# A change to a kernel

A Trainium2 kernel in Tile for eight cores. Each change is traced through the code before it is run; then its result is given, and at the end why.

## The inputs

From the reference program:

~~~python
D_MODEL = 1024
BATCH = 1
SEQ = 1024
DEPTH = 2
LRU_WIDTH = D_MODEL
LRU_BLOCKS = 8
LRU_BLOCK = LRU_WIDTH // LRU_BLOCKS
CONV_WIDTH = 4
LRU_C = 8.0
HEAD_DIM = 64
N_Q_HEADS = D_MODEL // HEAD_DIM
N_KV_HEADS = 2
GQA_GROUP = N_Q_HEADS // N_KV_HEADS
ATTN_WIDTH = N_Q_HEADS * HEAD_DIM
KV_WIDTH = N_KV_HEADS * HEAD_DIM
WINDOW = 128
REL_BUCKETS = 32
REL_MAX_DIST = 128
CHUNK = 128
GMLP_WIDTH = 2 * D_MODEL
GMLP_GROUPS = 8
GMLP_GROUP_DIM = GMLP_WIDTH // GMLP_GROUPS
EPS = 1e-6
N_EVEN = (DEPTH + 1) // 2
N_ODD = DEPTH // 2
IN_A_SPLITS = (LRU_WIDTH, LRU_WIDTH, ATTN_WIDTH, KV_WIDTH, KV_WIDTH, ATTN_WIDTH)
IN_A_WIDTH = sum(IN_A_SPLITS)
OUT_A_WIDTH = LRU_WIDTH + ATTN_WIDTH
IN_C_WIDTH = 3 * GMLP_WIDTH
kernel_name = "hybrid_rglru_swa_sink_chunked_gmlp"
~~~

The reference program's inputs, by name, type and shape, before any split over the cores:

~~~text
x: bfloat16 [1, 1024, 1024]
norm_a: bfloat16 [1, 1024]
w_in_a: bfloat16 [1, 1024, 4352]
conv_w: bfloat16 [1, 4, 1024]
conv_b: bfloat16 [1, 1024]
gate_a_w: bfloat16 [1, 8, 128, 128]
gate_a_b: bfloat16 [1, 1024]
gate_x_w: bfloat16 [1, 8, 128, 128]
gate_x_b: bfloat16 [1, 1024]
lru_lambda: bfloat16 [1, 1024]
q_norm_g: bfloat16 [1, 64]
k_norm_g: bfloat16 [1, 64]
sinks: bfloat16 [1, 16]
w_out_a: bfloat16 [1, 2048, 1024]
rel_bias: bfloat16 [32, 16]
norm_c: bfloat16 [1, 1024]
w_in_c: bfloat16 [1, 1024, 6144]
ln_v_g: bfloat16 [1, 2048]
ln_v_b: bfloat16 [1, 2048]
spatial_w: bfloat16 [1, 8, 128, 128]
spatial_b: bfloat16 [1, 8, 128]
w_out_c: bfloat16 [1, 2048, 1024]
~~~

## The kernel

This version passes the check below.

~~~python
import math
import numpy as np
import ml_dtypes
from concourse import mybir
import concourse.bass as bass
BF = mybir.dt.bfloat16
F32 = mybir.dt.float32
ALU = mybir.AluOpType
ACT = mybir.ActivationFunctionType
AX = mybir.AxisListType
EPS = 1e-6
GROUPS = [list(range(8))]
EIGHT = ("core_a", "core_b", "hbm")
def input_shard_spec():
    return {
        "conv_w": (None, None, EIGHT),
        "conv_b": (None, EIGHT),
        "gate_a_w": (None, EIGHT, None, None),
        "gate_a_b": (None, EIGHT),
        "gate_x_w": (None, EIGHT, None, None),
        "gate_x_b": (None, EIGHT),
        "lru_lambda": (None, EIGHT),
    }
def _tables():
    ident = np.eye(128, dtype=np.float32)
    anti = ident[::-1]
    causal = np.triu(np.ones((128, 128), np.float32))
    consts = np.concatenate([ident, anti, causal], 1)
    w = np.arange(384)
    dist = 255 - w
    ok = (dist >= 0) & (dist < 128)
    d = np.where(ok, dist, 0)
    df = np.maximum(d, 1).astype(np.float32)
    large = 16 + (np.log(df / np.float32(16)) / np.float32(math.log(8.0)) * 16).astype(np.int32)
    bucket = np.where(d < 16, d, np.minimum(large, 31))
    hot = np.zeros((33, 384), np.float32)
    hot[bucket[ok], w[ok]] = 1.0
    hot[32, ~ok] = 1.0
    first = np.zeros((8, 1), np.float32)
    first[0] = -1e9
    return consts.astype(ml_dtypes.bfloat16), hot.astype(ml_dtypes.bfloat16), first
def kernel(tc, ins, outs):
    nc = tc.nc
    out = outs[0]
    ins = {k: v[:] for k, v in ins.items()}
    consts_np, hot_np, first_np = _tables()
    consts_d = nc.inline_tensor(consts_np, name="tab_consts")
    hot_d = nc.inline_tensor(hot_np, name="tab_hot")
    first_d = nc.inline_tensor(first_np, name="tab_first")
    pid = nc.sync.partition_id()
    V, S, T, P = nc.vector, nc.scalar, nc.tensor, nc.gpsimd
    with tc.sbuf_pool(name="per", bufs=1) as per:
        def st(shape, dt, name):
            return per.tile(shape, dt, name=name)
        stream = []
        DATA = mybir.DependencyInfo(mybir.DependencyClass.Sync, mybir.DependencyReason.DATA)
        def load(dst, src, after=None):
            i = nc.sync.dma_start(out=dst, in_=src)
            if len(stream) >= 4:
                tc.add_manual_dep(i.ins, stream[-4].ins.name, DATA, reason="throttle")
            if after is not None:
                tc.add_manual_dep(i.ins, after.ins.name, DATA, reason="behind the gather")
            stream.append(i)
        E = mybir.EngineType
        man = tc.manual_schedule(engines={E.PE, E.DVE, E.Activation, E.Pool, E.SP})
        man.__enter__()
        x_own = st([128, 1024], BF, "x_own")
        xr = ins["x"][0]
        load(x_own[:], xr[bass.ds(pid * 128, 128), :])
        woa = [per.tile([128, 2, 1024], BF, name=f"woa{i}", tag=f"woa{i}") for i in range(8)]
        late = [2, 10, 3, 11]
        def wslot(name, i):
            return per.tile([128, 8, 512], BF, name=name, tag=f"wic{i}")
        wts = st([128, 8, 128], BF, "wts")
        bst = st([128, 8], F32, "bst")
        ncg = st([128, 8], F32, "ncg")
        ident = st([128, 384], BF, "ident")
        recvL = st([128, 8, 128], BF, "recvL")
        recvA = st([128, 8, 128], BF, "recvA")
        I128 = ident[:, 0:128]
        J128 = ident[:, 128:256]
        causT = ident[:, 256:384]
        S.dma_start(out=ident[:], in_=consts_d[:])
        pool_a_cm = tc.sbuf_pool(name="pa", bufs=1)
        pa = pool_a_cm.__enter__()
        ps_cm = tc.psum_pool(name="psa", bufs=1)
        ps = ps_cm.__enter__()
        def at(shape, dt, name, bufs=1, tag=None):
            return pa.tile(shape, dt, name=name, bufs=bufs, tag=tag or name)
        def bank(dt=F32):
            return ps.tile([128, 512 if dt == F32 else 1024], dt, name="s", tag="s", bufs=4)
        def wide():
            return ps.tile([128, 1024], F32, name="w", tag="w", bufs=2)
        hT = at([128, 8, 8, 128], BF, "hT")
        recvG = at([128, 8, 128], BF, "recvG")
        coll = tc.collective(replica_groups=GROUPS, shared_outs=[hT[:], recvL[:], recvG[:]], sems=6, stream="a")
        cc = coll.__enter__()
        w_in = ins["w_in_a"][0].rearrange("(k p) n -> p k n", p=128)
        wkv = at([128, 8, 256], BF, "wkv")
        for q in range(2):
            load(wkv[:, q * 4:q * 4 + 4, :], w_in[:, q * 4:q * 4 + 4, 3072:3328])
        x_prev = at([128, 1024], BF, "x_prev", 1, "xp")
        load(x_prev[:], xr[bass.ds(((pid + 7) % 8) * 128, 128), :])
        pm = at([128, 1], F32, "pm")
        nc.sync.dma_start(out=pm[:], in_=first_d[bass.ds(pid, 1), :].broadcast_to([128, 1]))
        wq = [wslot("wq0", 8), wslot("wq1", 0)]
        wa = at([128, 3, 8, 128], BF, "wa")
        def load_q(n, parts):
            for q in parts:
                load(wq[n][:, 2 * q:2 * q + 2], w_in[:, 2 * q:2 * q + 2, 2048 + n * 512:2560 + n * 512])
        def load_a(i, off, after=None):
            load(wa[:, i], w_in[:, :, bass.ds(pid * 128 + off, 128)], after)
        load_a(0, 0)
        load_q(0, [0])
        prm = at([128, 24], BF, "prm")
        S.dma_start(out=prm[:, 0:8], in_=ins["norm_a"][0].rearrange("(k p) -> p k", p=128))
        relb = at([33, 16], BF, "relb")
        hot = at([33, 384], BF, "hot")
        V.memset(relb[32:33, :], -1e9)
        S.dma_start(out=relb[0:32, :], in_=ins["rel_bias"])
        S.dma_start(out=hot[:], in_=hot_d[:])
        gqk = at([128, 2, 64], BF, "gqk")
        P.dma_start(out=gqk[:, 0], in_=ins["q_norm_g"].broadcast_to([128, 64]))
        P.dma_start(out=gqk[:, 1], in_=ins["k_norm_g"].broadcast_to([128, 64]))
        for i, nm in enumerate(["conv_b", "gate_a_b", "gate_x_b", "lru_lambda"]):
            P.dma_start(out=prm[:, 20 + i:21 + i], in_=ins[nm].rearrange("o p -> p o"))
        prf = at([128, 8], F32, "prf")
        epst = st([128, 3], F32, "epst")
        V.memset(epst[:, 2:3], -0.5)
        six = st([128, 1], F32, "six")
        V.memset(six[:], 1.0 / 16)
        V.memset(epst[:, 0:1], EPS)
        V.memset(epst[:, 1:2], 64 * EPS)
        V.tensor_scalar(prf[:], prm[:, 0:8], 32.0, None, ALU.mult)
        pf = bank()
        T.matmul(pf[0:16, 0:384], lhsT=relb[:], rhs=hot[:], start=True, stop=True)
        fb = at([16, 384], BF, "fb")
        V.tensor_copy(fb[:], pf[0:16, 0:384])
        fd = nc.dram_tensor("bias_rows", [16, 384], BF)
        def norm_stats(x, both):
            sq = at([128, 1024], BF, "sq", 1, "t2k")
            ssx = at([128, 2], F32, "ssx", 2)
            rsx = at([128, 1], F32, "rsx", 2)
            S.activation(sq[:, 0:512], x[:, 0:512], ACT.Square, accum_out=ssx[:, 0:1])
            if both:
                V.scalar_tensor_tensor(sq[:, 512:1024], x[:, 512:1024], 1.0, x[:, 512:1024], ALU.mult, ALU.mult, accum_out=ssx[:, 1:2])
            else:
                S.activation(sq[:, 512:1024], x[:, 512:1024], ACT.Square, accum_out=ssx[:, 1:2])
            return ssx, rsx
        def norm_pow(ssx, rsx):
            V.scalar_tensor_tensor(rsx[:], ssx[:, 0:1], 1024 * EPS, ssx[:, 1:2], ALU.add, ALU.add)
            P.tensor_tensor(rsx[:], rsx[:], epst[:, 2:3], ALU.pow)
        def norm_diag(rsx):
            rsl = at([128, 1], F32, "rsl", 2)
            dgx = at([128, 2, 128], BF, "dgx", 2)
            rhi = at([128, 1], BF, "rhi", 2)
            V.tensor_copy(rhi[:], rsx[:])
            V.tensor_scalar(dgx[:, 0, :], I128, rsx[:], None, ALU.mult)
            V.tensor_tensor(rsl[:], rsx[:], rhi[:], ALU.subtract)
            V.tensor_scalar(dgx[:, 1, :], I128, rsl[:], None, ALU.mult)
            return dgx
        def norm_mm(x, dgx, pt, q, n):
            for k in range(n):
                kk = q * n + k
                for c in range(2):
                    T.matmul(pt[:, k, :], lhsT=x[:, kk * 128:(kk + 1) * 128], rhs=dgx[:, c, :], start=(k == 0 and c == 0), stop=(k == n - 1 and c == 1))
        def norm_lo(hi, lo, pts):
            for kk in range(8):
                V.scalar_tensor_tensor(lo[:, kk, :], pts[kk], prf[:, kk:kk + 1], hi[:, kk, :], ALU.mult, ALU.subtract)
        hi_o = at([128, 8, 128], BF, "hi_o")
        lo_o = at([128, 8, 128], BF, "lo_o")
        hi_p = at([128, 8, 128], BF, "hi_p", 1, "xap")
        lo_p = at([128, 8, 128], BF, "lo_p", 1, "xbp")
        so = norm_stats(x_own, True)
        norm_pow(*so)
        sp = norm_stats(x_prev, False)
        dgo = norm_diag(so[1])
        pto = [bank()[:, 0:256].rearrange("p (k t) -> p k t", k=2) for _ in range(4)]
        for q in range(4):
            norm_mm(x_own, dgo, pto[q], q, 2)
            ks = slice(2 * q, 2 * q + 2)
            last_hi = V.tensor_tensor(hi_o[:, ks, :], pto[q], prf[:, ks].unsqueeze(2).broadcast_to([128, 2, 128]), ALU.mult)
            sl = hT[:, ks, :, :]
            inc = cc.remote_dma_broadcast_einops(sl, hi_o[:, ks, :], remote_sem=cc.sems[q], repeat="R p k t -> S p k R t")
            cc.wait_inc(cc.sems[q], inc, acquire=[sl])
            if q == 0:
                norm_pow(*sp)
        dgp = norm_diag(sp[1])
        ptp = wide()[:].rearrange("p (q k t) -> p q k t", q=2, k=4)
        for q in range(2):
            norm_mm(x_prev, dgp, ptp[:, q], q, 4)
        norm_lo(hi_o, lo_o, [pto[kk // 2][:, kk % 2] for kk in range(8)])
        for kk in range(8):
            S.activation(hi_p[:, kk, :], ptp[:, kk // 4, kk % 4], ACT.Copy, scale=prf[:, kk:kk + 1])
        norm_lo(hi_p, lo_p, [ptp[:, kk // 4, kk % 4] for kk in range(8)])
        h_own = (hi_o, lo_o)
        h_prev = (hi_p, lo_p)
        load_a(1, 1024, last_hi)
        load_q(0, [1, 2, 3])
        load_q(1, [0, 1, 2, 3])
        load_a(2, 3328)
        P.dma_start(out=fd[:], in_=fb[:])
        gw = at([128, 256], BF, "gw")
        P.dma_start(out=gw[:, 0:128], in_=ins["gate_a_w"][0, 0])
        P.dma_start(out=gw[:, 128:256], in_=ins["gate_x_w"][0, 0])
        P.dma_start(out=prm[:, 16:20], in_=ins["conv_w"][0].rearrange("w p -> p w"))
        snk = at([128, 16], BF, "snk")
        P.dma_start(out=snk[:], in_=ins["sinks"][0:1, :].broadcast_to([128, 16]))
        P.dma_start(out=prm[:, 8:16], in_=ins["norm_c"][0].rearrange("(k p) -> p k", p=128))
        bsb = at([128, 8], BF, "bsb")
        wsn = at([128, 8, 128], BF, "wsn")
        bias = at([128, 16, 256], BF, "bias")
        fap = fd[:]
        for q in range(4):
            load(bias[:, 4 * q:4 * q + 4], bass.AP(fap.tensor, q * 4 * 384, [[1, 128], [384, 4], [1, 256]]))
        def bias_mask(q):
            V.tensor_scalar(bias[:, 4 * q:4 * q + 4, 0:128], bias[:, 4 * q:4 * q + 4, 0:128], pm[:], None, ALU.add)
        w_oa = ins["w_out_a"][0].rearrange("(k p) n -> p k n", p=128)
        w_ic = ins["w_in_c"][0].rearrange("(k p) n -> p k n", p=128)
        w_oc = ins["w_out_c"][0].rearrange("(k p) n -> p k n", p=128)
        for i in range(8):
            for q in range(2):
                load(woa[i][:, q], w_oa[:, 2 * i + q])
        wic = {}
        def load_c(n):
            if n not in late:
                t = wslot(f"wic{n}", n)
                wic[n] = [t[:, 0:4, :], t[:, 4:8, :]]
            for q in range(4):
                load(wic[n][q // 2][:, (q % 2) * 2:(q % 2) * 2 + 2], w_ic[:, 2 * q:2 * q + 2, n * 512:(n + 1) * 512])
        prl = at([128, 16], F32, "prl")
        s2 = at([128, 1], F32, "s2")
        ns2 = at([128, 1], F32, "ns2")
        l1 = at([128, 1], F32, "l1")
        l2 = at([128, 1], F32, "l2")
        hba = at([128, 2], F32, "hba")
        gf = at([128, 64], F32, "gf")
        nsnk = at([128, 16], F32, "nsnk")
        snkf = at([128, 16], F32, "snkf")
        dg = at([128, 4, 128], BF, "dg")
        def derive_1():
            V.tensor_copy(prl[:, 12:16], prm[:, 20:24])
            V.scalar_tensor_tensor(gf[:], gqk[:, 0], 8.0, gqk[:, 1], ALU.mult, ALU.mult)
            lam = prl[:, 15:16]
            V.tensor_scalar(l1[:], lam, -1.0, None, ALU.mult)
            V.tensor_tensor(l2[:], l1[:], lam, ALU.min)
            V.tensor_scalar(hba[:], prl[:, 13:15], 0.5, None, ALU.mult)
            S.activation(l2[:], l2[:], ACT.Exp)
            S.activation(l2[:], l2[:], ACT.Ln, bias=1.0)
        def derive_2():
            V.scalar_tensor_tensor(s2[:], l1[:], 0.0, l2[:], ALU.max, ALU.add)
            V.tensor_scalar(ns2[:], s2[:], -8.0, None, ALU.mult)
            V.tensor_scalar(s2[:], s2[:], -4.0, None, ALU.mult)
            V.tensor_copy(prl[:, 0:12], prm[:, 8:20])
            V.tensor_scalar(nsnk[:], snk[:], -1.0, None, ALU.mult)
            V.tensor_copy(snkf[:], snk[:])
            V.tensor_copy(ncg[:], prl[:, 0:8])
            for k in range(4):
                V.tensor_scalar(dg[:, k, :], I128, prl[:, 8 + k:9 + k], None, ALU.mult)
        kT = at([128, 2, 2, 256], BF, "kT")
        vt = at([128, 2, 2, 72], BF, "vt")
        V.memset(vt[:, :, :, 64:65], 2.0)
        def inv_norm(src, heads):
            w = heads * 64
            sqk = at([128, 512], F32, "sqk", 1, "t2k")
            ss = at([128, 8], F32, "ss", 2)
            S.activation(sqk[:, 0:w], src, ACT.Square)
            V.tensor_reduce(ss[:, 0:heads], sqk[:, 0:w].rearrange("p (a b) -> p a b", a=heads), AX.X, ALU.add)
            V.tensor_scalar(ss[:, 0:heads], ss[:, 0:heads], 64 * EPS, None, ALU.add)
            P.tensor_tensor(ss[:, 0:heads], ss[:, 0:heads], epst[:, 2:3].broadcast_to([128, heads]), ALU.pow)
            return ss[:, 0:heads].unsqueeze(2).broadcast_to([128, heads, 64])
        def keys_mm(h):
            hi, lo = h
            pk = bank()
            for k in range(8):
                T.matmul(pk[:, 0:256], lhsT=hi[:, k, :], rhs=wkv[:, k, :], start=(k == 0), stop=False)
            for k in range(8):
                T.matmul(pk[:, 0:128], lhsT=lo[:, k, :], rhs=wkv[:, k, 0:128], start=False, stop=(k == 7))
            return pk
        def keys_norm(pk, slot):
            rs = inv_norm(pk[:, 0:128], 2)
            S.copy(vt[:, slot, :, 0:64], pk[:, 128:256].rearrange("p (g d) -> p g d", g=2))
            k32 = at([128, 2, 64], F32, "k32", 2)
            kg = at([128, 2, 64], F32, "kg", 2)
            khl = at([128, 2, 2, 2, 64], BF, "khl", 2)
            V.tensor_tensor(kg[:], pk[:, 0:128].rearrange("p (g d) -> p g d", g=2), gf[:].unsqueeze(1).broadcast_to([128, 2, 64]), ALU.mult)
            V.tensor_tensor(k32[:], kg[:], rs, ALU.mult)
            V.tensor_copy(khl[:, :, 0, :, :], k32[:].unsqueeze(2).broadcast_to([128, 2, 2, 64]))
            V.tensor_tensor(khl[:, :, 1, :, :], k32[:].unsqueeze(2).broadcast_to([128, 2, 2, 64]), khl[:, :, 0, :, :], ALU.subtract)
            return khl
        def keys_t(khl, slot):
            pt = bank(BF)
            for g in range(2):
                for c in range(2):
                    T.transpose(pt[:, (g * 2 + c) * 128:(g * 2 + c + 1) * 128], khl[:, g, c].rearrange("p a b -> p (a b)"), I128)
            V.tensor_copy(kT[:, :, :, slot * 128:(slot + 1) * 128], pt[:, 0:512].rearrange("p (g c t) -> p g c t", g=2, c=2))
        qT = [at([128, 8, 128], BF, f"qT{n}") for n in range(2)]
        def queries(n):
            hi, lo = h_own
            pq = bank()
            for c, h in enumerate((hi, lo)):
                for k in range(8):
                    T.matmul(pq[:], lhsT=h[:, k, :], rhs=wq[n][:, k, :], start=(k == 0 and c == 0), stop=(k == 7 and c == 1))
            return pq
        def queries_scale(pq, rs):
            q32 = at([128, 8, 64], F32, "q32", 1)
            V.tensor_tensor(q32[:], pq[:].rearrange("p (h d) -> p h d", h=8), rs, ALU.mult)
            return q32
        def queries_split(q32):
            qhl = at([128, 8, 2, 64], BF, "qhl", 1)
            V.tensor_copy(qhl[:, :, 0, :], q32[:])
            V.tensor_tensor(qhl[:, :, 1, :], q32[:], qhl[:, :, 0, :], ALU.subtract)
            return qhl
        def queries_t(n, qhl):
            pt = bank(BF)
            for h in range(8):
                T.transpose(pt[:, h * 128:(h + 1) * 128], qhl[:, h].rearrange("p a b -> p (a b)"), I128)
            S.copy(qT[n][:, 0:4].rearrange("p h t -> p (h t)"), pt[:, 0:512])
            return pt
        def queries_t2(n, pt):
            V.tensor_copy(qT[n][:, 4:8].rearrange("p h t -> p (h t)"), pt[:, 512:1024])
        def scores(g):
            sc = wide()
            sv = sc[:].rearrange("p (h j) -> p h j", h=4)
            kg = g // 2
            for b in range(2):
                T.matmul(sv[:, 2 * b:2 * b + 2, :], lhsT=J128, rhs=bias[:, 4 * g + 2 * b:4 * g + 2 * b + 2, :], start=True, stop=False)
                for h in range(2):
                    hd = 4 * g + 2 * b + h
                    for c in range(2):
                        T.matmul(sv[:, 2 * b + h, :], lhsT=qT[hd // 8][:, hd % 8, :], rhs=kT[:, kg, c, :], start=False, stop=(h == 1 and c == 1))
            return sv
        def softmax(g, sv):
            mx = at([128, 4], F32, "mx", 2)
            es = at([128, 4], F32, "es", 2)
            pe = at([128, 4, 256], BF, "pe", 2)
            hs = slice(4 * g, 4 * g + 4)
            V.tensor_reduce(mx[:], sv, AX.X, ALU.max)
            V.scalar_tensor_tensor(mx[:], mx[:], -1.0, nsnk[:, hs], ALU.mult, ALU.min)
            P.tensor_tensor(es[:], mx[:], snkf[:, hs], ALU.add)
            for h in range(4):
                S.activation(pe[:, h, :], sv[:, h, :], ACT.Exp, bias=mx[:, h:h + 1])
            S.activation(es[:], es[:], ACT.Exp)
            return pe, es
        def probs_t(g, pe, on_act=False):
            pp = bank(BF)
            for h in range(4):
                for c in range(2):
                    T.transpose(pp[:, (h * 2 + c) * 128:(h * 2 + c + 1) * 128], pe[:, h, c * 128:(c + 1) * 128], I128)
            pT = at([128, 4, 2, 128], BF, "pT", 2)
            (S.copy if on_act else V.tensor_copy)(pT[:].rearrange("p h c q -> p (h c q)"), pp[:])
            return pT
        def values(g, pT, es):
            kg = g // 2
            po = bank()
            for h in range(4):
                for c in range(2):
                    T.matmul(po[:, h * 72:h * 72 + 65], lhsT=pT[:, h, c, :], rhs=vt[:, c, kg, 0:65], start=(c == 0), stop=(c == 1))
            pov = po[:, 0:288].rearrange("p (h d) -> p h d", h=4)
            rd = at([128, 4], F32, "rd", 2)
            V.scalar_tensor_tensor(rd[:], es[:], 2.0, pov[:, :, 64], ALU.mult, ALU.add)
            V.reciprocal(rd[:], rd[:])
            V.tensor_tensor(yb[:, g * 256:(g + 1) * 256].rearrange("p (h d) -> p h d", h=4), pov[:, :, 0:64], rd[:].unsqueeze(2).broadcast_to([128, 4, 64]), ALU.mult)
        zaT = at([128, 3 + 1024], BF, "zaT")
        V.memset(zaT[:, 0:3], 0.0)
        xa = at([128, 1024], BF, "xa")
        sg = at([128, 1024], BF, "sg")
        ti = at([128, 1024], F32, "ti")
        aa = at([128, 1024], F32, "aa")
        a2 = at([128, 1024], F32, "a2")
        hbuf = a2
        def zmat(m, hh):
            p = bank()
            for k in range(8):
                T.matmul(p[:], lhsT=wa[:, m, k, :], rhs=hT[:, k, hh * 4:hh * 4 + 4, :], start=(k == 0), stop=(k == 7))
            return p
        def gate_t(p):
            tg = at([128, 512], F32, "tg", 1)
            S.activation(tg[:], p[:], ACT.Tanh, scale=0.5)
            return tg
        def gate_m(p, tg, hh, dst):
            V.scalar_tensor_tensor(dst[:, hh * 512:(hh + 1) * 512], tg[:], 1.0, p[:], ALU.add, ALU.mult)
        def gate(p, hh, dst):
            gate_m(p, gate_t(p), hh, dst)
        def lru_in(hh):
            sl = slice(hh * 512, (hh + 1) * 512)
            pxa = bank()
            for k in range(4):
                T.matmul(pxa[:], lhsT=dg[:, k, :], rhs=zaT[:, hh * 512 + k:hh * 512 + k + 512], start=(k == 0), stop=(k == 3))
            S.activation(xa[:, sl], pxa[:], ACT.Identity, bias=prl[:, 12:13])
        def lru_gates(hh):
            sl = slice(hh * 512, (hh + 1) * 512)
            pri = wide()
            pr = pri[:, 0:512]
            pi = pri[:, 512:1024]
            T.matmul(pr, lhsT=gw[:, 0:128], rhs=xa[:, sl], start=True, stop=True)
            T.matmul(pi, lhsT=gw[:, 128:256], rhs=xa[:, sl], start=True, stop=True)
            tr = aa[:, sl]
            S.activation(tr, pr, ACT.Tanh, bias=hba[:, 0:1], scale=0.5)
            S.activation(ti[:, sl], pi, ACT.Tanh, bias=hba[:, 1:2], scale=0.5)
            S.activation(a2[:, sl], tr, ACT.Exp, bias=ns2[:], scale=ns2[:])
            S.activation(tr, tr, ACT.Exp, bias=s2[:], scale=s2[:])
            V.scalar_tensor_tensor(ti[:, sl], ti[:, sl], 1.0, xa[:, sl], ALU.add, ALU.mult)
        def a2a(dst, src, i):
            inc = cc.remote_dma_broadcast_einops(dst, src, remote_sem=cc.sems[i], rearrange="R p S f -> S p R f")
            cc.wait_inc(cc.sems[i], inc, acquire=[dst])
        yb = at([128, 1024], BF, "yb", 1, "xp")
        pk1 = keys_mm(h_own)
        derive_1()
        kh1 = keys_norm(pk1, 1)
        P.dma_start(out=wsn[:], in_=ins["spatial_w"][0].rearrange("g t s -> t g s"))
        P.dma_start(out=bsb[:], in_=ins["spatial_b"][0].rearrange("g t -> t g"))
        derive_2()
        pz = [zmat(0, 0), zmat(0, 1)]
        for hh in range(2):
            S.copy(zaT[:, 3 + hh * 512:3 + (hh + 1) * 512], pz[hh][:])
        pk0 = keys_mm(h_prev)
        sgb = at([128, 8, 128], BF, "sgb", 1, "xap")
        yT = at([128, 8, 128], BF, "yT", 1, "xbp")
        yf = yT[:].rearrange("p a b -> p (a b)")
        sgbf = sgb[:].rearrange("p a b -> p (a b)")
        kh0 = keys_norm(pk0, 0)
        pg0 = zmat(1, 0)
        keys_t(kh1, 1)
        lru_in(0)
        lru_in(1)
        gate(pg0, 0, sg)
        pg1 = zmat(1, 1)
        keys_t(kh0, 0)
        lru_gates(0)
        for q in range(4):
            bias_mask(q)
        gate(pg1, 1, sg)
        lru_gates(1)
        pq0 = queries(0)
        rs0 = inv_norm(pq0[:], 8)
        S.activation(a2[:], a2[:], ACT.Sqrt, bias=six[:], scale=-1.0 / 16)
        pq1 = queries(1)
        def lru_mul(hh):
            sl = slice(hh * 512, (hh + 1) * 512)
            P.tensor_tensor(ti[:, sl], a2[:, sl], ti[:, sl], ALU.mult)
        def lru_scan(hh):
            sl = slice(hh * 512, (hh + 1) * 512)
            V.tensor_tensor_scan(hbuf[:, sl], aa[:, sl], ti[:, sl], 0.0 if hh == 0 else hbuf[:, 511:512], ALU.mult, ALU.add)
        def lru_out(hh):
            sl = slice(hh * 512, (hh + 1) * 512)
            P.tensor_tensor(yf[:, sl], hbuf[:, sl], sg[:, sl], ALU.mult)
        q0 = queries_scale(pq0, rs0)
        qh0 = queries_split(q0)
        lru_mul(0)
        rs1 = inv_norm(pq1[:], 8)
        lru_mul(1)
        pb0 = zmat(2, 0)
        tb0 = gate_t(pb0)
        qp0 = queries_t(0, qh0)
        queries_t2(0, qp0)
        lru_scan(0)
        gate_m(pb0, tb0, 0, sgbf)
        pw = bank(BF)
        for g in range(8):
            T.transpose(pw[:, g * 128:(g + 1) * 128], wsn[:, g, :], I128)
        sc = {}
        sm = {}
        pT = {}
        sc[0] = scores(0)
        sm[0] = softmax(0, sc[0])
        V.tensor_tensor(wts[:], pw[:].rearrange("p (g t) -> p g t", g=8), causT.unsqueeze(1).broadcast_to([128, 8, 128]), ALU.mult)
        q1 = queries_scale(pq1, rs1)
        qh1 = queries_split(q1)
        pb1 = zmat(2, 1)
        tb1 = gate_t(pb1)
        sc[1] = scores(1)
        qp1 = queries_t(1, qh1)
        pT[0] = probs_t(0, sm[0][0], True)
        sm[1] = softmax(1, sc[1])
        queries_t2(1, qp1)
        lru_out(0)
        lru_scan(1)
        lru_out(1)
        gate_m(pb1, tb1, 1, sgbf)
        a2a(recvL[:], yT[:], 4)
        a2a(recvG[:], sgb[:], 5)
        coll.__exit__(None, None, None)
        sc[2] = scores(2)
        values(0, pT[0], sm[0][1])
        pT[1] = probs_t(1, sm[1][0], True)
        sm[2] = softmax(2, sc[2])
        sc[3] = scores(3)
        values(1, pT[1], sm[1][1])
        sm[3] = softmax(3, sc[3])
        pacc = wide()
        def out_a(src, ks, ns):
            for k in ks:
                for n in ns:
                    T.matmul(pacc[:, n * 512:(n + 1) * 512], lhsT=src[:, k % 8, :], rhs=woa[k // 2][:, k % 2, n * 512:(n + 1) * 512], start=(k == 0), stop=(k == 15))
        out_a(recvL, range(0, 2), range(2))
        pT[2] = probs_t(2, sm[2][0])
        out_a(recvL, range(2, 4), range(2))
        values(2, pT[2], sm[2][1])
        pT[3] = probs_t(3, sm[3][0])
        out_a(recvL, range(4, 6), range(2))
        def att_t(n):
            py = bank(BF)
            for k in range(4):
                T.transpose(py[:, k * 128:(k + 1) * 128], yb[:, (n * 4 + k) * 128:(n * 4 + k + 1) * 128], I128)
            V.tensor_tensor(recvA[:, n * 4:n * 4 + 4, :], py[:, 0:512].rearrange("p (k t) -> p k t", k=4), recvG[:, n * 4:n * 4 + 4, :], ALU.mult)
        att_t(0)
        values(3, pT[3], sm[3][1])
        out_a(recvL, range(6, 8), range(2))
        out_a(recvA, range(8, 12), [0])
        att_t(1)
        V.tensor_copy(bst[:], bsb[:])
        out_a(recvA, range(8, 10), [1])
        for n in [4, 5, 6, 7, 8, 0, 9, 1]:
            load_c(n)
        for i, n in enumerate(late):
            wic[n] = [per.tile([128, 4, 512], BF, name=f"wic{n}_{h}", tag=f"woa{2 * i + h}")[:] for h in range(2)]
        for n in [10, 2, 11, 3]:
            load_c(n)
        pool_a_cm.__exit__(None, None, None)
        with tc.sbuf_pool(name="pc", bufs=1, reuse_waits="tile") as pc:
            def ct(shape, dt, name, bufs=1):
                return pc.tile(shape, dt, name=name, bufs=bufs)
            woc = [ct([128, 2, 1024], BF, f"woc{i}") for i in range(8)]
            lng = ct([128, 2048], BF, "lng")
            lnb = ct([128, 2048], BF, "lnb")
            P.dma_start(out=lng[:], in_=ins["ln_v_g"].broadcast_to([128, 2048]))
            P.dma_start(out=lnb[:], in_=ins["ln_v_b"].broadcast_to([128, 2048]))
            for i in range(8):
                for q in range(2):
                    load(woc[i][:, q], w_oc[:, 2 * i + q])
            x1 = st([128, 1024], F32, "x1")
            x1b = ct([128, 1024], BF, "x1b")
            sq1 = ct([128, 512], BF, "sq1")
            ss1 = ct([128, 2], F32, "ss1")
            hc = ct([128, 8, 128], BF, "hc")
            ptx = ps.tile([128, 2048], BF, name="w", tag="w", bufs=2)
            def residual(n):
                sl = slice(n * 512, (n + 1) * 512)
                V.tensor_tensor(x1b[:, sl], pacc[:, sl], x_own[:, sl], ALU.add)
                V.tensor_tensor(x1[:, sl], pacc[:, sl], x_own[:, sl], ALU.add)
            def norm_c_t(n):
                for k in range(4):
                    T.transpose(ptx[:, n * 1024 + k * 128:n * 1024 + (k + 1) * 128], x1b[:, (n * 4 + k) * 128:(n * 4 + k + 1) * 128], I128)
                V.tensor_tensor(hc[:, 4 * n:4 * n + 4, :], ptx[:, n * 1024:n * 1024 + 512].rearrange("p (k t) -> p k t", k=4), ncg[:, 4 * n:4 * n + 4].unsqueeze(2).broadcast_to([128, 4, 128]), ALU.mult)
                S.activation(sq1[:], x1[:, n * 512:(n + 1) * 512], ACT.Square, accum_out=ss1[:, n:n + 1])
            def zmm(p, n, ks):
                for k in ks:
                    T.matmul(p, lhsT=hc[:, k, :], rhs=wic[n][k // 4][:, k % 4, :], start=(k == 0), stop=(k == 7))
            out_a(recvA, range(12, 16), [0])
            residual(0)
            out_a(recvA, range(10, 14), [1])
            norm_c_t(0)
            out_a(recvA, range(14, 16), [1])
            residual(1)
            pv = [bank() for _ in range(4)]
            for n in range(4):
                zmm(pv[n][:], 4 + n, range(0, 4))
                if n == 0:
                    norm_c_t(1)
            rv = ct([128, 1], F32, "rv")
            hr = ct([128, 1], F32, "hr")
            hr2 = ct([128, 1], F32, "hr2")
            V.tensor_tensor(rv[:], ss1[:, 0:1], ss1[:, 1:2], ALU.add)
            V.tensor_scalar(rv[:], rv[:], 1.0 / 1024, EPS, ALU.mult, ALU.add)
            P.tensor_tensor(hr[:], rv[:], epst[:, 2:3], ALU.pow)
            V.scalar_tensor_tensor(hr2[:], hr[:], 0.5, hr[:], ALU.mult, ALU.mult)
            V.tensor_scalar(hr[:], hr[:], 0.5, None, ALU.mult)
            bn = ct([128, 4, 6], F32, "bn")
            for n in range(4):
                zmm(pv[n][:], 4 + n, range(4, 8))
                V.bn_stats(bn[:, n, :], pv[n][:])
            mv = ct([128, 2], F32, "mv")
            V.bn_aggr(mv[:], bn[:].rearrange("p a b -> p (a b)"))
            c1 = ct([128, 1], F32, "c1")
            c0 = ct([128, 1], F32, "c0")
            V.scalar_tensor_tensor(c1[:], rv[:], EPS, mv[:, 1:2], ALU.mult, ALU.add)
            P.tensor_tensor(c1[:], c1[:], epst[:, 2:3], ALU.pow)
            V.scalar_tensor_tensor(c0[:], mv[:, 0:1], -1.0, c1[:], ALU.mult, ALU.mult)
            vn = ct([128, 2048], BF, "vn")
            for n in range(4):
                sl = slice(n * 512, (n + 1) * 512)
                S.activation(vn[:, sl], pv[n][:], ACT.Identity, bias=c0[:], scale=c1[:])
            for n in range(4):
                sl = slice(n * 512, (n + 1) * 512)
                V.tensor_tensor(vn[:, sl], vn[:, sl], lng[:, sl], ALU.mult)
                V.tensor_tensor(vn[:, sl], vn[:, sl], lnb[:, sl], ALU.add)
            yc = ct([128, 2048], BF, "yc")
            ycT = ct([128, 16, 128], BF, "ycT")
            acc = []
            def yc_t(j):
                pt = bank(BF)
                for k in range(4):
                    T.transpose(pt[:, k * 128:(k + 1) * 128], yc[:, (j * 4 + k) * 128:(j * 4 + k + 1) * 128], I128)
                S.copy(ycT[:, j * 4:j * 4 + 4, :], pt[:, 0:512].rearrange("p (k t) -> p k t", k=4))
            def out_c(n, j):
                for k in range(j * 4, j * 4 + 4):
                    T.matmul(acc[n][:, 0:512], lhsT=ycT[:, k, :], rhs=woc[k // 2][:, k % 2, n * 512:(n + 1) * 512], start=(k == 0), stop=(k == 15))
            for j in range(4):
                sl = slice(j * 512, (j + 1) * 512)
                new = bank if j else wide
                pg, pu = new()[:, 0:512], new()[:, 0:512]
                zmm(pg, 8 + j, range(8))
                tgc = ct([128, 512], F32, "tgc", 2)
                bc = ct([128, 512], F32, "bc", 2)
                S.activation(tgc[:], pg, ACT.Tanh, scale=hr[:])
                zmm(pu, j, range(8))
                psg = bank()
                for g in range(2):
                    gg = 2 * j + g
                    T.matmul(psg[:, g * 256:(g + 1) * 256], lhsT=wts[:, gg, :], rhs=vn[:, gg * 256:(gg + 1) * 256], start=True, stop=True)
                V.scalar_tensor_tensor(tgc[:], tgc[:], 1.0, pg, ALU.add, ALU.mult)
                for g in range(2):
                    gs = slice(g * 256, (g + 1) * 256)
                    V.scalar_tensor_tensor(bc[:, gs], psg[:, gs], bst[:, 2 * j + g:2 * j + g + 1], tgc[:, gs], ALU.add, ALU.mult)
                V.scalar_tensor_tensor(yc[:, sl], pu, hr2[:], bc[:], ALU.mult, ALU.mult)
                if j > 0:
                    if j == 1:
                        acc.append(wide())
                    yc_t(j - 1)
                    out_c(0, j - 1)
            acc.append(wide())
            for j in range(3):
                out_c(1, j)
            yc_t(3)
            ob = ct([128, 1024], BF, "ob")
            ov = out[0].rearrange("(r p) n -> p r n", p=128)
            for n in range(2):
                a, b = n * 512, (n + 1) * 512
                out_c(n, 3)
                V.tensor_tensor(ob[:, a:b], acc[n][:, 0:512], x1[:, a:b], ALU.add)
                gp = per.tile([128, 8, b - a], BF, name=f"gat{n}", tag=f"wic{4 + n}")[:]
                with tc.collective(replica_groups=GROUPS, shared_outs=[gp], sems=1, stream=f"out{n}") as oc:
                    (r,) = oc.sems
                    inc = oc.remote_dma_broadcast_einops(gp, ob[:, a:b], remote_sem=r, repeat="R p f -> S p R f")
                    oc.wait_inc(r, inc, acquire=[gp])
                nc.sync.dma_start(out=ov[:, :, a:b], in_=gp)
        man.__exit__(None, None, None)
        ps_cm.__exit__(None, None, None)
~~~

## The check

Each version is built for the chip and then run in the instruction-level simulator with its race detector on. The run must end, and the outputs must be finite and agree with the reference within bounds. A version can fail by a data race, a semaphore race, a deadlock, NaN or inf, wrong values, a read of memory that it has not written, or a refusal by the build. The simulator fills memory that was never written with NaN and refuses most reads of bytes that still belong to an earlier tile. Tile gives a tile its slot at its first write; tiles of one tag take their slots in the order in which the code first writes them, while other ready work may be reordered; a deadlock over slots is found when the kernel is built.

## Change 1, to the kernel above

~~~diff
--- before.py
+++ after.py
@@ -3,6 +3,7 @@
 import ml_dtypes
 from concourse import mybir
 import concourse.bass as bass
+from concourse.replica_groups import get_cc_xor_peer_info
 BF = mybir.dt.bfloat16
 F32 = mybir.dt.float32
 ALU = mybir.AluOpType
@@ -587,15 +588,14 @@
                 V.tensor_tensor(vn[:, sl], vn[:, sl], lnb[:, sl], ALU.add)
             yc = ct([128, 2048], BF, "yc")
             ycT = ct([128, 16, 128], BF, "ycT")
-            acc = []
+            gat = [per.tile([128, 8, w], BF, name=f"gat{n}", tag=f"wic{4 + n}")[:] for n, w in enumerate([512, 256, 256])]
+            oc_cm = tc.collective(replica_groups=GROUPS, shared_outs=gat, sems=3, stream="out")
+            oc = oc_cm.__enter__()
             def yc_t(j):
                 pt = bank(BF)
                 for k in range(4):
                     T.transpose(pt[:, k * 128:(k + 1) * 128], yc[:, (j * 4 + k) * 128:(j * 4 + k + 1) * 128], I128)
                 S.copy(ycT[:, j * 4:j * 4 + 4, :], pt[:, 0:512].rearrange("p (k t) -> p k t", k=4))
-            def out_c(n, j):
-                for k in range(j * 4, j * 4 + 4):
-                    T.matmul(acc[n][:, 0:512], lhsT=ycT[:, k, :], rhs=woc[k // 2][:, k % 2, n * 512:(n + 1) * 512], start=(k == 0), stop=(k == 15))
             for j in range(4):
                 sl = slice(j * 512, (j + 1) * 512)
                 new = bank if j else wide
@@ -615,25 +615,41 @@
                     V.scalar_tensor_tensor(bc[:, gs], psg[:, gs], bst[:, 2 * j + g:2 * j + g + 1], tgc[:, gs], ALU.add, ALU.mult)
                 V.scalar_tensor_tensor(yc[:, sl], pu, hr2[:], bc[:], ALU.mult, ALU.mult)
                 if j > 0:
-                    if j == 1:
-                        acc.append(wide())
                     yc_t(j - 1)
-                    out_c(0, j - 1)
-            acc.append(wide())
-            for j in range(3):
-                out_c(1, j)
-            yc_t(3)
             ob = ct([128, 1024], BF, "ob")
             ov = out[0].rearrange("(r p) n -> p r n", p=128)
-            for n in range(2):
-                a, b = n * 512, (n + 1) * 512
-                out_c(n, 3)
-                V.tensor_tensor(ob[:, a:b], acc[n][:, 0:512], x1[:, a:b], ALU.add)
-                gp = per.tile([128, 8, b - a], BF, name=f"gat{n}", tag=f"wic{4 + n}")[:]
-                with tc.collective(replica_groups=GROUPS, shared_outs=[gp], sems=1, stream=f"out{n}") as oc:
-                    (r,) = oc.sems
-                    inc = oc.remote_dma_broadcast_einops(gp, ob[:, a:b], remote_sem=r, repeat="R p f -> S p R f")
-                    oc.wait_inc(r, inc, acquire=[gp])
-                nc.sync.dma_start(out=ov[:, :, a:b], in_=gp)
+            pieces = [(0, 512), (512, 768), (768, 1024)]
+            acc = [wide(), wide(), bank()]
+            def out_c(n, ks):
+                a, b = pieces[n]
+                for k in ks:
+                    T.matmul(acc[n][:, 0:b - a], lhsT=ycT[:, k, :], rhs=woc[k // 2][:, k % 2, a:b], start=(k == 0), stop=(k == 15))
+            out_c(0, range(0, 12))
+            yc_t(3)
+            out_c(1, range(0, 8))
+            for n in range(3):
+                a, b = pieces[n]
+                if n == 0:
+                    out_c(0, range(12, 16))
+                elif n == 1:
+                    out_c(1, range(8, 16))
+                else:
+                    out_c(2, range(0, 16))
+                V.tensor_tensor(ob[:, a:b], acc[n][:, 0:b - a], x1[:, a:b], ALU.add)
+            for arm in tc.SwitchCoreId([E.Pool], n=128):
+                rank = arm.logical % 8
+                if not rank:
+                    oc.wait_entry_barrier(synchronizes=gat)
+                for n, (a, b) in enumerate(pieces):
+                    if rank:
+                        peer = get_cc_xor_peer_info(arm.logical, rank, node_id_4=arm.node_id_4)
+                        oc.remote_dma(gat[n][:, rank, :], ob[:, a:b], remote_sem=oc.sems[n], pid=peer.peer_pid, routing_id=peer.peer_routing_id, dma_engine_mask=peer.peer_dma_mask)
+                    else:
+                        total = sum(bin(get_cc_xor_peer_info(arm.logical + r, r, node_id_4=arm.node_id_4).peer_dma_mask).count("1") for r in range(1, 8))
+                        oc.wait_inc(oc.sems[n], total, acquire=[gat[n]])
+            oc_cm.__exit__(None, None, None)
+            for n, (a, b) in enumerate(pieces):
+                nc.sync.dma_start(out=ov[:, 0, a:b], in_=ob[:, a:b])
+                nc.sync.dma_start(out=ov[:, 1:8, a:b], in_=gat[n][:, 1:8, :])
         man.__exit__(None, None, None)
         ps_cm.__exit__(None, None, None)
~~~

### Trace

1. The hunks in order.
 - An import of `get_cc_xor_peer_info`.
 - `gat` gives three tiles, [128,8,512], [128,8,256] and [128,8,256], on tags `wic4`, `wic5`, `wic6`. One collective with three semaphores is entered before the gating loop. `acc = []` and the old `out_c` go.
 - In the loop, the `acc.append(wide())` at j == 1 and `out_c(0, j - 1)` go.
 - At the end: three column pieces, `acc = [wide(), wide(), bank()]`, a new `out_c(n, ks)`, a `SwitchCoreId` on Pool with `remote_dma` or `wait_inc`, and six output DMAs on sync. The per-half `remote_dma_broadcast_einops` with its `wait_inc` goes.

2. Is a contraction step dropped or doubled? Piece 0 takes k 0–11, then 12–15. Piece 1 takes 0–7, then 8–15. Piece 2 takes 0–15. Each has `start` at k=0 and `stop` at k=15, once. k reads `woc[k // 2][:, k % 2, a:b]`; k=0 gives woc0 row 0, k=9 gives woc4 row 1, k=15 gives woc7 row 1. `out_c(0, range(0, 12))` reads ycT 0–11, which `yc_t(0..2)` wrote; `yc_t(3)` precedes the first k≥12. The sums are complete.

3. PSUM: tag `w` is two slots of 4 KiB, tag `s` four of 2 KiB, eight banks in all. At j=0, `pg` and `pu` take the two `w` slots after `pacc` and `ptx` are finished. Their last readers are the `tgc` and `yc` instructions of j=0. Then acc[0] and acc[1] take those slots, one live matmul group per slot, so no `first_mm` clears another group's bits. acc[2] is a `bank()` created before the `pt` of `yc_t(3)`, but its slot comes at its first write, inside `out_c(2, range(0, 16))`, after that `pt` was written. Earlier `s` tiles all have readers that precede it in written order. No slot cycle appears.

4. Operands of the added sum: `V.tensor_tensor(ob[:, a:b], acc[n][:, 0:b - a], x1[:, a:b], ALU.add)` has one PSUM input and one SBUF input. The widths are 512, 256, 256 on both sides. The Trainium skill's PSUM page allows VectorE one PSUM tensor input, and here there is exactly one.

5. Do the gather buffers fit and are their slots free? A `wic` slot is 8·512·2 = 8192 bytes per partition; the gather tiles are 8192, 4096 and 4096. wic4–wic6 are last read by `zmm(pv[n][:], 4 + n, range(4, 8))`, which stands before the collective is entered. wic7 is untouched. The loop reads wic 8–11 and 0–3 only. As far as these slots go, entering early therefore depends on older PE reads.

6. Who sends to whom? In an arm, `rank = arm.logical % 8`. For rank 5, the peer by xor is 5^5 = 0, with slot `gat[n][:, 5, :]`. For rank 1, 1^1 = 0, slot 1; for rank 7, 7^7 = 0, slot 7. Every non-zero rank sends only to rank 0. Rank 0 sends nothing and nobody sends to ranks 1–7.

7. The counts on rank 0: `total` sums mask bits for r = 1..7 of `get_cc_xor_peer_info(arm.logical + r, r, ...)`, the same call as each sender's, since `logical + r` has rank r. One semaphore per piece, seven sends each, so no semaphore is shared between pieces. Whether one increment per masked engine is what arrives is a library matter not printed.

8. Could a sender write into rank 0's `gat` before PE there has finished with wic4? Only rank 0 has `oc.wait_entry_barrier(synchronizes=gat)`. The senders call `remote_dma` of the same collective, as the removed form called the broadcast with no barrier line. Whether `remote_dma` waits by itself is not printed, so this remains open and cannot carry the verdict.

9. On rank 0, `ov[:, 0, a:b]` gets its own `ob` and `ov[:, 1:8, a:b]` gets slots 1–7 from ranks 1–7. Row block r equals rank r, so rank 0's output is right.

10. The output DMAs stand after the switch and outside any arm, so all eight cores execute them. Take rank 3. Its `gat[0][:, 1:8, :]` was written by no local line, and by step 6 by no peer. `oc.wait_inc(..., acquire=[gat[n]])`, which hands the bytes over, is in the `else` branch and runs on rank 0 only. The `wait_entry_barrier(synchronizes=gat)` also runs only there.

11. What lies in those bytes on rank 3? The wic4 slot holds `w_in_c` columns 2048–2559, loaded by `load_c(4)`. The sync DMA would copy them to row blocks 1–7. This is a read of bytes that still hold the earlier tile. The removed broadcast filled all eight slots on every core, and its `acquire=[gp]` ran on every core; both are gone for ranks 1–7.

12. Should the read be allowed, rank 3's `out` would have its own rows (384–511) placed at rows 0–127, and weights elsewhere: finite and wrong. Only a comparison restricted to core 0 would hide that, and the read itself would still take place. No printed line says that the other outputs are ignored.

13. Weighing: PSUM, slots, contraction and rank 0's gather hold together. On seven of eight cores the closing DMA reads `gat[n][:, 1:8, :]`, which has no writer there, certain on every schedule and met before any value is compared. Wrong values on those cores come next, and the unseen barrier in the senders ranks after both. The forecast is a refused read of another tile's data, with some chance that only core 0 matters and the stale bytes go unnoticed.

Verdict before the run: it reads memory that it has not written, or goes out of bounds (chance of passing: 33 in 100).

### Result

The version read memory that it had not written, or went out of bounds.

~~~text
concourse.bass_interp.WorkerFailure: Worker process crashed during simulation: 7 (exit code 1)
Worker 7 raised RuntimeError: Attempt to read data for sbuf tensor gat0_1049 (id: 164) accessed memory that's potentially conflicting with
- wic4_850 (line 74, id: 123)
~~~

## Trying a fix

Steps 10 and 11 found this: worker 7 is a non-zero rank, `gat0_1049` (id 164) is its unfilled `gat[0]`, and `wic4_850` (line 74, id 123) is the earlier tile. Every core needs all eight slots filled and acquired; a broadcast per piece supplies both.

~~~diff
--- before.py
+++ after.py
@@ -637,19 +637,10 @@
                     out_c(2, range(0, 16))
                 V.tensor_tensor(ob[:, a:b], acc[n][:, 0:b - a], x1[:, a:b], ALU.add)
-            for arm in tc.SwitchCoreId([E.Pool], n=128):
-                rank = arm.logical % 8
-                if not rank:
-                    oc.wait_entry_barrier(synchronizes=gat)
-                for n, (a, b) in enumerate(pieces):
-                    if rank:
-                        peer = get_cc_xor_peer_info(arm.logical, rank, node_id_4=arm.node_id_4)
-                        oc.remote_dma(gat[n][:, rank, :], ob[:, a:b], remote_sem=oc.sems[n], pid=peer.peer_pid, routing_id=peer.peer_routing_id, dma_engine_mask=peer.peer_dma_mask)
-                    else:
-                        total = sum(bin(get_cc_xor_peer_info(arm.logical + r, r, node_id_4=arm.node_id_4).peer_dma_mask).count("1") for r in range(1, 8))
-                        oc.wait_inc(oc.sems[n], total, acquire=[gat[n]])
+            for n, (a, b) in enumerate(pieces):
+                inc = oc.remote_dma_broadcast_einops(gat[n], ob[:, a:b], remote_sem=oc.sems[n], repeat="R p f -> S p R f")
+                oc.wait_inc(oc.sems[n], inc, acquire=[gat[n]])
             oc_cm.__exit__(None, None, None)
             for n, (a, b) in enumerate(pieces):
-                nc.sync.dma_start(out=ov[:, 0, a:b], in_=ob[:, a:b])
-                nc.sync.dma_start(out=ov[:, 1:8, a:b], in_=gat[n][:, 1:8, :])
+                nc.sync.dma_start(out=ov[:, :, a:b], in_=gat[n])
         man.__exit__(None, None, None)
         ps_cm.__exit__(None, None, None)
~~~

Each broadcast fills slots 0 to 7 on every core, and each output DMA waits through `acquire=[gat[n]]` before reading them. The three pieces, three semaphores and early collective stay; the sends to rank 0 alone go. Collective `a` already uses several broadcasts under one entry. The remaining risks are the early entry over the `wic` slots and the new PSUM order, neither yet run to the end; both look sound on the printed code. Chance of passing: 88 in 100.

The patched version passed the check.

The pass confirms that broadcasting every piece to every core ends the refused read, and that the early entry and the new PSUM order hold in the simulator; the patched version was not run on a chip. It cures the fault but gives up the gather to rank 0 alone, and leaves the import unused. "Every core needs all eight slots" is false: a core that does not read `gat` needs none. "worker 7 is a non-zero rank" is inferred, as its rank is not printed.

## Why change 1 failed

The check's rule decides: most reads are refused while the bytes still belong to an earlier tile, and the closing DMA's read of `gat` is one of them. Before the change, the `repeat="R p f -> S p R f"` broadcast filled all eight slots on every core. `oc.wait_inc` only declares a coming count and supplies no data.

On a chip, not run, ranks 1 to 7 would store old weight bytes into their `out`.

The trace in hindsight. Steps 10 and 11 decided it and hold in what they say of the missing writer.

Step 10 is false in saying that `wait_inc` "hands the bytes over": it only declares a count, and later accesses to the acquired buffer wait for it. Steps 10 and 11 are also false in treating the acquire as missing on ranks 1 to 7: the output DMAs stand after the join of the arms and wait for the largest count over the arms, and the join pads the other arms up to it. What ranks 1 to 7 lack is the data itself.

Step 12's doubt about ignored outputs stays open. The failing run stopped at the read, and the patched version gathers the full output on every core, so neither run shows whose `out` is compared. The wrong values that step 13 puts second were not reached.

Step 8's doubt about the senders' barrier, and steps 6 and 7, which rested on the unprinted xor helper, were not settled: the patched version has no `remote_dma`. It does bear out steps 2 to 5, whose lines it keeps.

To carry over. When an all-to-all gather becomes a gather to one core, check on every other core each later read of the gather buffer. Either keep such reads off the cores that have no writer, or see that the bytes which each core reads are written there first.
